# A change to a kernel

A Trainium2 kernel in Tile. Each change is traced through the code before it is run; then its result is given, and at the end why.

## The inputs

From the reference program:

~~~python
D_MODEL = 2048
BATCH = 1
SEQ = 512
DEPTH = 1
N_META = 16
CHUNK = 128
PAD = CHUNK - N_META
A_HEADS = 8
A_DK = 64
A_DV = 2 * A_DK
Q_W = A_HEADS * 2 * A_DK
V_W = A_HEADS * A_DV
D_SSM = D_MODEL
S_HEADDIM = 64
S_HEADS = D_SSM // S_HEADDIM
S_GROUPS = 4
S_HPG = S_HEADS // S_GROUPS
S_STATE = 128
S_CONV = 4
CONV_DIM = D_SSM + 2 * S_GROUPS * S_STATE
SPLIT_SIZES = [Q_W, Q_W, V_W, V_W, D_SSM, CONV_DIM, S_HEADS, D_MODEL, D_MODEL]
P_IN = sum(SPLIT_SIZES)
SPLIT_IDX = [int(v) for v in np.cumsum(SPLIT_SIZES)[:-1]]
EPS = 1e-6
NEG = -1e30
kernel_name = 'hybrid_diffattn_ssd_gated_merge'
_first_inputs = setup_inputs
_narrow_inputs = setup_inputs
~~~

The reference program's inputs, by name, type and shape:

~~~text
x: float32 [1, 512, 2048]
meta: float32 [16, 2048]
norm_g: float32 [1, 2048]
w_in: float32 [1, 2048, 13344]
conv_w: float32 [1, 4, 3072]
conv_b: float32 [1, 3072]
dt_bias: float32 [1, 32]
a_log: float32 [1, 32]
d_skip: float32 [1, 32]
ssm_norm_g: float32 [1, 2048]
lam_q1: float32 [1, 64]
lam_k1: float32 [1, 64]
lam_q2: float32 [1, 64]
lam_k2: float32 [1, 64]
subln_g: float32 [1, 128]
w_br_attn: float32 [1, 1024, 2048]
w_br_ssm: float32 [1, 2048, 2048]
w_out: float32 [1, 2048, 2048]
final_g: float32 [2048]
~~~

## The kernel

This version passes the check below. Parts that the changes do not touch are left out, as marked.

~~~python
from contextlib import ExitStack
import numpy as np
import concourse.bass as bass
import concourse.tile as tile
from concourse import mybir
from concourse._compat import with_exitstack
from concourse.masks import make_identity
F32 = mybir.dt.float32
F32R = mybir.dt.float32r
AF = mybir.ActivationFunctionType
ALU = mybir.AluOpType
PSUM = bass.MemoryType.PSUM
DRAM = bass.MemoryType.DRAM
P = 128
D = 2048
S = 512
M = 16
L = S + M
HL = L // 2
KT = D // P
NT = S // P
OUT = (KT, P, S)
EPS = 1e-6
NH = 8
NG = 4
HPG = 8
LAM_INIT = 0.2
FAR = 1e33
MA_FIRST = 4
C_Q, C_K, C_V, C_G, C_Z, C_X = 0, 1024, 2048, 3072, 4096, 6144
C_B, C_C, C_DT, C_MA, C_MS = 8192, 8704, 9216, 9248, 11296
ORDER = ("P1", "P6", "P7", "P4", "P2", "P3", "P5")
ORDER_FIRST = ("P1", "P2")
ORDER_REST = ("P6", "P7", "P4", "P3", "P5")
K_IN = (list(range(8)), list(range(8, 16)))
K_ATT = ([0, 2, 4, 6], [1, 3, 5, 7])
K_OUT = (list(range(0, KT, 2)), list(range(1, KT, 2)))
K_SSM = ([4 * g + j for g in range(NG) for j in range(2)], [4 * g + 2 + j for g in range(NG) for j in range(2)])
def plan():
    def gate(name, i):
        return (name, i, "S", "in", [({"ma": C_MA, "ms": C_MS, "z": C_Z}[name] + 256 * i, 256)])
    jobs = [("kva", 0, "A", "in", [(C_K, P), (C_V, P)]),
            ("ma", 0, "F", "in", [(C_MA, 256)]), ("dt", 0, "F", "dt", [(0, 32)]),
            ("ma", 1, "F", "in", [(C_MA + 256, 256)])]
    for h in range(NH):
        jobs.append(("kv", h, "S", "in", [(C_K + P * h, P), (C_V + P * h, P)]))
        jobs.append(("qg", h, "S", "in", [(C_Q + P * h, P), (C_G + P * h, P)]))
    jobs += [gate("ma", i) for i in range(2, MA_FIRST)]
    for g in range(NG):
        jobs.append(("bc", g, "S", "in", [(C_B + P * g, P), (C_C + P * g, P)]))
    for j in range(8):
        jobs.append(("xs", j, "S", "in", [(C_X + 256 * j, 256)]))
    rest = [("ma", i) for i in range(MA_FIRST, 8)] + [("ms", i) for i in range(8)]
    for g in range(NG):
        jobs += [gate("z", 2 * g), gate("z", 2 * g + 1)]
        for _ in range((2, 2, 2, 6)[g]):
            jobs.append(gate(*rest.pop(0)))
    for i in range(8):
        jobs.append(("ya", i, "F", "att", [(256 * i, 256)]))
    for i in range(8):
        jobs.append(("ys", i, "S", "ssm", [(256 * i, 256)]))
    for i in range(8):
        jobs.append(("out", i, "F" if i == 0 else "S", "out", [(256 * i, 256)]))
    return jobs
def halves(mat):
    return {"in": K_IN, "att": K_ATT, "ssm": K_SSM, "out": K_OUT}[mat]
def pack_weights(mats):
    out = []
    for _, _, form, mat, cols in plan():
# ... lines 70 to 79 left out
        else:
            if mat == "dt":
                w = np.concatenate([w, np.zeros_like(w)])
            kt = 1024 // w.shape[2]
            out.append(w.reshape(-1, kt, P, w.shape[2]).transpose(0, 2, 1, 3).reshape(-1, P, 1024))
    return np.ascontiguousarray(np.concatenate(out, axis=0))
@with_exitstack
def block_kernel(ctx, tc, t_in, out):
    nc = tc.nc
    act, dve, pool, pe, sp = nc.scalar, nc.vector, nc.gpsimd, nc.tensor, nc.sync
    wd = t_in["w_all"]
    jobs = plan()
    const = ctx.enter_context(tc.tile_pool(name="const", bufs=1))
    wp = ctx.enter_context(tc.tile_pool(name="wp", bufs=1))
    xb = ctx.enter_context(tc.tile_pool(name="xb", bufs=1))
    dram = ctx.enter_context(tc.tile_pool(name="dram", bufs=1, space=DRAM))
    pss = ctx.enter_context(tc.tile_pool(name="pss", bufs=1, space=PSUM))
    def side_ps():
        return pss.tile([P, 512], F32, tag="s", bufs=4, name="s_ps")
    def dense_ps():
        return psd.tile([P, 512], F32, tag="d", bufs=ps_bufs, name="d_ps")
    d_ths = dram.tile([KT, P, S], F32, name="d_ths")
    d_tha = dram.tile([KT, P, S], F32, name="d_tha")
    d_t1 = dram.tile([KT, P, S], F32, name="d_t1")
    d_yg = dram.tile([2, 2, P, 8, 256], F32, name="d_yg")
    d_oa = dram.tile([2, 2, P, 4, 256], F32, name="d_oa")
    d_acs = dram.tile([32, S], F32, name="d_acs")
    d_dt = dram.tile([32, L], F32, name="d_dt")
    d_x = dram.tile([24, P, L], F32, name="d_x")
    d_sz = dram.tile([KT, P, S], F32, name="d_sz")
    tiles_of = []
    n_tiles = 0
    for _, _, form, mat, _ in jobs:
        n = 2 if form == "A" else {"att": 2, "dt": 1}.get(mat, 4)
        tiles_of.append(list(range(n_tiles, n_tiles + n)))
        n_tiles += n
    WB = 5
    wt = {}
    wstate = {"next": 0, "done": 0}
    def pump(most=1 << 30):
        while wstate["next"] < min(wstate["done"] + WB, n_tiles, most):
            i = wstate["next"]
            w = wp.tile([P, 1024], F32, tag="w", bufs=WB, name="w")
            sp.dma_start(w, wd[i])
            wt[i] = w
            wstate["next"] += 1
    def release(n=1):
        wstate["done"] += n
        pump()
    def split(src, n=512):
        h = wp.tile([P, 512], F32R, tag="wh", bufs=5, name="wh")
        l = wp.tile([P, 512], F32R, tag="wl", bufs=5, name="wl")
        act.activation(h[:, :n], src, AF.Copy)
        dve.tensor_tensor(l[:, :n], src, h[:, :n].bitcast(F32), ALU.subtract)
        return h, l
    def padd(dst, a, b):
        pool.tensor_tensor(dst, a, b, ALU.add)
    def psub(dst, a, b):
        pool.tensor_tensor(dst, a, b, ALU.subtract)
    def vsub(dst, a, b):
        dve.tensor_tensor(dst, a, b, ALU.subtract)
    def vadd(dst, a, b):
        dve.tensor_tensor(dst, a, b, ALU.add)
    def pmul(dst, a, b):
        pool.tensor_tensor(dst, a, b, ALU.mult)
    tasks, active = [], []
    pace = {"space": 3, "since": 1 << 30, "max": 3, "steps": 1}
    def run_side():
        pace["since"] += 1
        if tasks and len(active) < pace["max"] and pace["since"] >= pace["space"]:
            active.append(tasks.pop(0))
            pace["since"] = 0
        for g in list(active):
            if next(g, 0) is not None:
                active.remove(g)
    def drain():
        while tasks or active:
            run_side()
    xv = {}
    TOK = {"P1": "B11", "P5": "T1", "P6": "T2", "P7": "T3", "P4": "T4", "P2": "B21", "P3": "B22"}
    parity = [0]
    def strassen(ji, width, lo, dst, fin, end=None, first=None):
        mat = jobs[ji][3]
        kp = 4 if mat == "att" else 8
        nu = kp // 4
        st = {}
        def block(b, u):
            at = {"A11": 0, "A21": 1, "A22": 2, "A12": 3}[b] * nu + u
            return wt[tiles_of[ji][at // 2]][:, (at % 2) * 512:(at % 2 + 1) * 512]
        def ahead(b, u):
            return wt[tiles_of[first][("A11", "A12").index(b)]][:, u * 512:(u + 1) * 512]
        def sums(p, u):
            us = slice(u * 512, (u + 1) * 512)
            pump()
            if p == "P6":
                if u == 0:
                    parity[0] ^= 1
                    for i in range(2):
                        st[("S1", "S2")[i]] = wp.tile([P, 1024], F32, tag=("S", "So")[i ^ parity[0]], bufs=1, name="S")
                vadd(st["S1"][:, us], block("A21", u), block("A22", u))
                vsub(st["S2"][:, us], st["S1"][:, us], block("A11", u))
            elif p == "P7":
                vsub(block("A21", u), block("A11", u), block("A21", u))
            elif p == "P3":
                vsub(block("A12", u), block("A12", u), st["S2"][:, us])
        def prep(p, u, block=block):
            pump()
            if p in ("P5", "P6"):
                return split(st["S1" if p == "P5" else "S2"][:, u * 512:(u + 1) * 512])
            r = split(block({"P1": "A11", "P7": "A21", "P4": "A22", "P2": "A12", "P3": "A12"}[p], u))
            if u == nu - 1:
                release(({"P1": 1, "P2": 1} if block == ahead else {"P7": 2, "P4": 1, "P3": 1}).get(p, 0))
            return r
        def ctile(tag):
            st[tag] = wp.tile([P, HL], F32, tag={"u4": "c1"}.get(tag, tag), bufs=1, name=tag)
            return st[tag][:, :width]
        def place(f, n, a, b=None):
            d = dst(f, n)
            for e, i, j in (d if isinstance(d, list) else [(d, width - d.shape[-1], width)]):
                if b is None:
                    act.activation(e, a[:, i:j], AF.Copy)
                else:
                    vadd(e, a[:, i:j], b[:, i:j])
            return d
        def quadrant(f, n, a, b=None):
            d = place(f, n, a, b)
            later(lambda: fin(f, n, d), 0 if end else 1)
        def post(p, ps):
            a = ps[:, :width]
            if p == "P1":
                act.activation(ctile("c1"), a, AF.Copy)
            elif p == "P6":
                vadd(ctile("u2"), a, st["c1"][:, :width])
                if first is not None:
                    quadrant(0, 0, st["u3"])
            elif p == "P7":
                vadd(ctile("u3"), a, st["u2"][:, :width])
            elif p == "P4":
                quadrant(1, 0, a, st["u3"])
            elif p == "P2":
                if first is not None:
                    vadd(ctile("u3"), a, st["c1"][:, :width])
                else:
                    quadrant(0, 0, a, st["c1"])
            elif p == "P3":
                vadd(ctile("u4"), a, st["u2"][:, :width])
                if end:
                    end(0, 1, st["u4"][:, :width])
                    end(1, 1, st["u3"][:, :width])
            else:
                ds = [place(f, 1, a, st[b]) for f, b in ((1, "u3"), (0, "u4"))]
                for f, d in zip((1, 0), ds):
                    later(lambda f=f, d=d: fin(f, 1, d), 0 if end else 1)
        def mm(p, u, h, l):
            if u == 0:
                st["ps"] = dense_ps()
            ps = st["ps"]
            xh, xl = xv[TOK[p]]
            for k in range(4):
                kk = 4 * u + k
                ks = slice(k * P, (k + 1) * P)
                for i, (a, x) in enumerate(((h, xh), (h, xl), (l, xh))):
                    pe.matmul(ps[:, :width], lhsT=a[:, ks], rhs=x[:, kk, lo:lo + width],
                              start=(kk == 0 and i == 0), stop=(kk == kp - 1 and i == 2))
            if u == nu - 1:
                later(lambda: post(p, ps))
        def unit(p, u, part):
            src = ahead if part is ORDER_FIRST else block
            return (lambda: sums(p, u)), (lambda: prep(p, u, src)), (lambda hl: mm(p, u, *hl))
        for part in (ORDER,) if first is None else (ORDER_FIRST, ORDER_REST):
            for p in part:
                for u in range(nu):
                    yield unit(p, u, part)
    def plain(ji, evac, lo=0, width=256, banks=None):
        mat = jobs[ji][3]
        nc_ = len(tiles_of[ji])
        st = {}
        def prep(c, u):
            pump()
            r = split(wt[tiles_of[ji][c]][:, u * 512:(u + 1) * 512])
            if u == 1:
                release(1)
            return r
        def tok(kk):
            if mat in ("att", "out"):
                return ("B11", "B12") if kk % 2 == 0 else ("B21", "B22"), kk // 2
            return ("B11", "B12") if kk < 8 else ("B21", "B22"), kk % 8
        def mm(c, u, h, l):
            first, last = c == 0 and u == 0, c == nc_ - 1 and u == 1
            if first:
                st["b"] = banks() if banks else [dense_ps() for _ in range(4)]
            for f in range(2):
                for n in range(2):
                    b = st["b"][2 * f + n]
                    for k in range(2):
                        q, ki = tok(4 * c + 2 * u + k)
                        xh, xl = xv[q[n]]
                        cs = slice(k * 2 * P + f * P, k * 2 * P + (f + 1) * P)
                        for i, (a, x) in enumerate(((h, xh), (h, xl), (l, xh))):
                            pe.matmul(b[:, :width], lhsT=a[:, cs], rhs=x[:, ki, lo:lo + width],
                                      start=(first and k == 0 and i == 0), stop=(last and k == 1 and i == 2))
                    if last:
                        evac(f, n, b[:, :width])
        for c in range(nc_):
            for u in range(2):
                yield None, (lambda c=c, u=u: prep(c, u)), (lambda hl, c=c, u=u: mm(c, u, *hl))
    SUMS, LOOK = 2, 3
    summed, waiting, posts = [], [], []
    def later(fn, units=1):
        if units == 0:
            fn()
        else:
            posts.append([units, fn])
    def run_posts():
        due, rest = [], []
        for e in posts:
            e[0] -= 1
            (rest if e[0] >= 0 else due).append(e)
        posts[:] = rest
        for _, fn in due:
            fn()
    def run_unit():
        hl, mm, beside, after = waiting.pop(0)
        mm(hl)
        run_posts()
        if after is not None:
            later(after, 6)
        if beside:
            for _ in range(pace["steps"]):
                run_side()
    def prepare():
        prep, *rest = summed.pop(0)
        waiting.append((prep(), *rest))
        if len(waiting) > LOOK:
            run_unit()
    def dense(units, beside=True, after=None, before=None):
        units = list(units)
        for i, (sums, prep, mm) in enumerate(units):
            if len(summed) >= SUMS:
                prepare()
            if before and i in before:
                before[i]()
            if sums:
                sums()
            summed.append((prep, mm, beside, after if i == len(units) - 1 else None))
    def flush_units():
        while summed:
            prepare()
        while waiting:
            run_unit()
    def flush():
        flush_units()
        while posts:
            run_posts()
    job_at = {(j[0], j[1]): ji for ji, j in enumerate(jobs)}
    def cload(name, shape, pl=None):
        t = (pl or const).tile(shape, F32, name=f"c_{name}")
        sp.dma_start(t, t_in[name])
        return t
    def xslot(pl, tag, shape):
        n = shape[0] * shape[1]
        t = pl.tile([P, 8 * (256 if pl is yp else HL)], F32R, tag=tag, bufs={"x": 8, "y": 6}[tag], name=tag)
        return t[:, :n].rearrange("p (k n) -> p k n", k=shape[0])
    def xsplit(dst, src, ks, eng=dve):
        h, l = dst
        act.activation(h[:, ks], src, AF.Copy)
        eng.tensor_tensor(l[:, ks], src, h[:, ks].bitcast(F32), ALU.subtract)
    gn = cload("norm_g", [P, KT])
    actx = ExitStack()
    yp = None
    ps_bufs = 3
    psd = actx.enter_context(tc.tile_pool(name="psd", bufs=1, space=PSUM))
    pso = actx.enter_context(tc.tile_pool(name="pso", bufs=1, space=PSUM))
    xt = actx.enter_context(tc.tile_pool(name="xt", bufs=1))
    gq = actx.enter_context(tc.tile_pool(name="gq", bufs=2))
    stx = ExitStack()
    st0 = stx.enter_context(tc.tile_pool(name="st0", bufs=1))
    xw = [xslot(xb, "x", (1, D))[:, 0].bitcast(F32) for _ in range(2)]
    xw += [xslot(xt, "y", (1, D))[:, 0].bitcast(F32) for _ in range(2)]
    rb = xslot(xt, "y", (2, HL)).bitcast(F32)
    for v in ("B11", "B22", "B21"):
        xv[v] = tuple(xslot(xb, "x", (8, HL)) for _ in range(2))
    xv["B12"] = tuple(xslot(xt, "y", (8, HL)) for _ in range(2))
    mw = wp.tile([P, 1024], F32, tag="S", bufs=1, name="S")
    quad = {v: st0.tile([P, 8, HL], F32, tag="q" + v, name=f"q_{v}") for v in ("B11", "B12", "B21", "B22")}
    QI = {"B11": 0, "B12": 1, "B22": 2, "B21": 3}
    q11, q12, q22, q21 = (quad[v] for v in ("B11", "B12", "B22", "B21"))
    HK = (slice(0, 4), slice(4, 8))
    def quad_load(v):
        for ks in HK:
            sp.dma_start(quad[v][:, ks], t_in["xT"][QI[v], :, ks])
    def token_load(t):
        sp.dma_start(xw[t], t_in["x"][t * P:(t + 1) * P])
# ... lines 373 to 375 left out
    token_load(1)
    quad_load("B11")
    pump(1)
    quad_load("B21")
    pump(2)
    token_load(2)
    token_load(3)
    quad_load("B12")
    pump(4)
    quad_load("B22")
    lv = st0.tile([P, 4, 64], F32, name="lv")
    sp.dma_start(lv, t_in["lam"])
    gat = cload("subln_g", [P, 1])
    ident = const.tile([P, P], F32, name="ident")
    make_identity(nc, ident)
    ones = const.tile([P, 1], F32, name="ones")
    pool.memset(ones, 1.0)
    mhalf = const.tile([P, 8], F32, name="mhalf")
    pool.memset(mhalf, -0.5)
    r5 = const.tile([P, NT + 1], F32, name="r5")
    ss = const.tile([P, NT + 1, 2], F32, name="ss")
    s5 = const.tile([P, NT + 1], F32, name="s5")
    nlam = const.tile([P, 1], F32, name="nlam")
    ls = const.tile([P, 2], F32, name="ls")
    dve.memset(ss, 0.0)
    MC = 2
    def squares(x, at, col, i):
        act.activation(x, x, AF.Square, accum_out=ss[at, col, i:i + 1])
    def token_scale(n):
# ... lines 405 to 418 left out
        for j in range(2):
            c = 2 * n + j + n
            pe.matmul(ps[:, j * P:(j + 1) * P], lhsT=r5[:, c:c + 1].to_broadcast([P, P]), rhs=ident,
                      start=True, stop=True)
        act.activation(rb[:, n, 8:], ps[:, :2 * P], AF.Copy)
        if n == 0:
            ps = side_ps()
            pe.matmul(ps[:, :M], lhsT=r5[:M, MC:MC + 1].to_broadcast([M, P]), rhs=ident[:M, :M],
                      start=True, stop=True)
            act.activation(rb[:, :, :8], ps[:, :M].rearrange("p (n t) -> p n t", n=2), AF.Copy)
    def raw(v, ks):
        g0, n = 8 * (int(v[1]) - 1), int(v[2]) - 1
        for k in range(ks.start, ks.stop):
            q = quad[v][:, k]
            dve.scalar_tensor_tensor(q, q, gn[:, g0 + k:g0 + k + 1], rb[:, n], ALU.mult, ALU.mult)
        xsplit(xv[v], quad[v][:, ks], ks)
    def x_t(v, d, p, m):
        for ks in HK:
            vsub(d[:, ks], p[:, ks], m[:, ks])
            xsplit(xv[v], d[:, ks], ks)
    def late(v, d, p, m):
        xv[v] = tuple(xslot(*((xb, "x") if v == "T1" else (xt, "y")), (8, HL)) for _ in range(2))
        x_t(v, d, p, m)
    def lam():
        for i in range(2):
            dve.tensor_tensor(lv[:, i, :], lv[:, 2 * i, :], lv[:, 2 * i + 1, :], ALU.mult)
        dve.tensor_reduce(ls, lv[:, 0:2, :], mybir.AxisListType.X, ALU.add)
        act.activation(ls, ls, AF.Exp)
        dve.scalar_tensor_tensor(nlam, ls[:, 1:2], -LAM_INIT, ls[:, 0:1], ALU.add, ALU.subtract)
        dve.tensor_scalar(gat, gat, 0.5 * (1.0 - LAM_INIT), None, ALU.mult)
    def natural(t, n):
        return [(t[:, 8 * n:8 * n + 8], 0, 8), (t[:, M + 256 * n:M + 256 * (n + 1)], 8, HL)]
    def gate_job(name, idx, spill):
        th = {}
        def dst(f, n):
            if f not in th:
                th[f] = gq.tile([P, S], F32, tag="gth", bufs=2, name="gth")
            return th[f][:, 256 * n:256 * (n + 1)]
        def fin(f, n, d):
            def squash():
                act.activation(d, d, AF.Tanh, scale=0.5)
                act.activation(d, d, AF.Copy, scale=0.5, bias=0.5)
                if n == 1:
                    sp.dma_start(spill[2 * idx + f], th[f])
            later(squash, 1)
        return strassen(job_at[name, idx], 256, 8, dst, fin)
    def plain_gate(idx):
        th = {}
        def evac(f, n, b):
            if n == 0:
                th[f] = gq.tile([P, S], F32, tag="gth", bufs=2, name="gth")
            d = th[f][:, 256 * n:256 * (n + 1)]
            if f == 0:
                act.activation(d, b, AF.Tanh, scale=0.5)
            else:
                dve.tensor_copy(d, b)
            def squash():
                if f == 1:
                    act.activation(d, d, AF.Tanh, scale=0.5)
                act.activation(d, d, AF.Copy, scale=0.5, bias=0.5)
                if n == 1:
                    sp.dma_start(d_tha[2 * idx + f], th[f])
            later(squash, 2)
        return list(plain(job_at["ma", idx], evac, 8, 256, lambda: [dense_ps() for _ in range(3)] + [side_ps()]))
    sel = const.tile([P, 32], F32, name="sel")
    padd(sel, ident[:, 0:32], ident[:, 32:64])
    for j in (2, 3):
        padd(sel, sel, ident[:, 32 * j:32 * j + 32])
    dtc = st0.tile([P, L], F32, tag="xh", name="xh")
    def dt_mm(w):
        for n in range(2):
            ps = side_ps()
            for k in range(KT):
                x = quad[(("B11", "B12") if k < 8 else ("B21", "B22"))[n]]
                j = k % 4
                pe.matmul(ps[32 * j:32 * j + 32, :HL], lhsT=w[:, 32 * k:32 * k + 32], rhs=x[:, k % 8],
# ... lines 495 to 497 left out
        def summed():
            for n in range(2):
                ns = slice(HL * n, HL * (n + 1))
                ps = side_ps()
                pe.matmul(ps[:32, :HL], lhsT=sel, rhs=dtc[:, ns], start=True, stop=True)
                act.activation(dtc[:32, ns], ps[:32, :HL], AF.Copy)
                sp.dma_start(d_dt[:, 8 * n:8 * n + 8], dtc[:32, HL * n:HL * n + 8])
                sp.dma_start(d_dt[:, M + 256 * n:M + 256 * (n + 1)], dtc[:32, HL * n + 8:HL * (n + 1)])
        later(summed, 2)
    def kv_job(hd, tiles, first=None):
        def dst(f, n):
            return natural(tiles["vT" if f else "kT"], n)
        return strassen(job_at["kv", hd], HL, 0, dst, lambda f, n, d: None, first=first)
    def dt_tile():
        pump()
        return wt[tiles_of[job_at["dt", 0]][0]]
    kv0 = {}
    kv0_units = list(kv_job(0, kv0, job_at["kva", 0]))
    ma0, ma1 = plain_gate(0), plain_gate(1)
    def begin():
        token_scale(0)
        raw("B11", HK[0])
    def second():
        token_scale(1)
        raw("B12", HK[0])
    dense(kv0_units[:4] + ma0[:5] + [(None, dt_tile, dt_mm)] + ma0[5:] + ma1 + kv0_units[4:8], before={
        0: begin, 1: lambda: raw("B11", HK[1]), 2: lambda: raw("B21", HK[0]), 3: lambda: raw("B21", HK[1]),
        5: second, 7: lambda: raw("B12", HK[1]), 9: lambda: raw("B22", HK[0]), 11: lambda: raw("B22", HK[1]),
        15: lambda: late("T1", q11, q12, q11), 17: lambda: late("T2", q11, q22, q11),
        20: lam, 22: lambda: late("T3", q12, q22, q12)})
    late("T4", q11, q21, q11)
    stx.close()
    atx = ExitStack()
    ab = atx.enter_context(tc.tile_pool(name="att", bufs=2))
    tb = ab.tile([P, 912], F32, tag="tb", bufs=1, name="tb")
    def qg_job(hd, qT, sg):
        def dst(f, n):
            return (sg if f else qT)[:, 256 * n:256 * (n + 1)]
        def fin(f, n, d):
            if f == 1:
                th = ab.tile([P, 256], F32, tag="gt", bufs=2, name="gt")
                act.activation(th, d, AF.Tanh, scale=0.5)
                later(lambda: dve.scalar_tensor_tensor(d, th, 1.0, d, ALU.add, ALU.mult))
        return strassen(job_at["qg", hd], 256, 8, dst, fin)
    def qk_parts(hd, qT, kT, qs, ks, kl):
        lo_, hi_ = slice(0, 64), slice(64, 128)
        scale = -0.125 * 2.0 ** (hd + 1)
        act.activation(qs[lo_, 0], qT[lo_], AF.Copy, scale=scale)
        act.activation(qs[hi_, 1], qT[hi_], AF.Copy, scale=scale)
        yield
        dve.scalar_tensor_tensor(qs[hi_, 0], qT[lo_], scale, qs[lo_, 0].bitcast(F32), ALU.mult, ALU.subtract)
        dve.scalar_tensor_tensor(qs[lo_, 1], qT[hi_], scale, qs[hi_, 1].bitcast(F32), ALU.mult, ALU.subtract)
        act.activation(ks[lo_, 0], kT[lo_], AF.Copy)
        act.activation(ks[hi_, 1], kT[hi_], AF.Copy)
        yield
        dve.tensor_tensor(kl[lo_], kT[lo_], ks[lo_, 0].bitcast(F32), ALU.subtract)
        dve.tensor_tensor(kl[hi_], kT[hi_], ks[hi_, 1].bitcast(F32), ALU.subtract)
        act.activation(ks[hi_, 0], kT[lo_], AF.Copy)
        act.activation(ks[lo_, 1], kT[hi_], AF.Copy)
        yield
    def attn_rows(hd, i, qs, ks, kl, vt, hs):
        slope = 2.0 ** -(hd + 1)
        n = M + (i + 1) * P
        n0 = min(n, 512)
        to = P * (3 - i)
        if i == 0:
            hs["sm"] = ab.tile([P, 2, NT], F32, tag="sm", bufs=2, name="sm")
            hs["o"] = pso.tile([P, NT, P], F32, tag="o", bufs=1, name="o_ps")
        sm, o_ps = hs["sm"], hs["o"]
        mn = ab.tile([P, 4], F32, tag="mn", bufs=3, name="mn")
        pr, pq = [], {}
        def scores(*maps):
            rows = slice(i * P, (i + 1) * P)
            todo = []
            for m in maps:
                pq[m] = [side_ps(), side_ps() if n > n0 else None]
                todo += [(m, ps, a, b) for ps, a, b in ((pq[m][0], 0, max(n0, 256)), (pq[m][1], n0, n))
                         if ps is not None]
            for m, ps, a, b in todo:
                pe.matmul(ps[:, :b - a], lhsT=qs[:, m, rows], rhs=ks[:, m, a:b], start=True, stop=False)
            for m, ps, a, b in todo:
                ms = slice(64 * m, 64 * m + 64)
                pe.matmul(ps[:, :b - a], lhsT=qs[ms, m, rows], rhs=kl[ms, a:b], start=False, stop=True)
        def biased(m):
            s_ = ab.tile([P, L], F32, tag="sc", bufs=SC, name="sc")
            dve.tensor_tensor_reduce(out=s_[:, :n0], in0=pq[m][0][:, :n0], in1=tb[:, to:to + n0], scale=1.0,
                                     scalar=FAR, op0=ALU.add, op1=ALU.min, accum_out=mn[:, m:m + 1])
            if n > n0:
                dve.tensor_tensor_reduce(out=s_[:, n0:n], in0=pq[m][1][:, :n - n0], in1=tb[:, to + n0:to + n], scale=1.0,
                                         scalar=FAR, op0=ALU.add, op1=ALU.min, accum_out=mn[:, 2 + m:3 + m])
            pr.append(s_)
# ... lines 589 to 607 left out
        cc = ab.tile([P, 1], F32, tag="cc", bufs=2, name="cc")
# ... lines 609 to 613 left out
        at = ab.tile([P, 4, P], F32, tag="at", bufs=1, name="at")
        ax = ab.tile([M, P], F32, tag="ax", bufs=1, name="ax")
# ... lines 616 to 628 left out
    def attn_out(hd, sg, hs):
        for _ in range(4):
            yield
        sm, o_ps = hs["sm"], hs["o"]
        ssq = ab.tile([P, NT], F32, tag="ssq", bufs=2, name="ssq")
        r0 = ab.tile([P, NT], F32, tag="r0", bufs=2, name="r0")
        og = ab.tile([P, NT, P], F32, tag="at", bufs=1, name="og")
# ... lines 636 to 654 left out
    def v_tokens(vT, vt):
        ps = side_ps()
        for j in range(4):
            pe.transpose(ps[:, j * P:(j + 1) * P], vT[:, j * P:(j + 1) * P], ident)
        px = side_ps()
        pe.transpose(px[:M, :P], vT[:, 4 * P:], ident)
        yield
        act.activation(vt[:, 0:4, :], ps, AF.Copy)
        act.activation(vt[:M, 4, :], px[:M, :P], AF.Copy)
        yield
    SC = 2
    def head_tasks(hd, qT, kT, vT, vt, sg):
        hs = {}
        qs = ab.tile([P, 2, S], F32R, tag="qs", bufs=1, name="qs")
        ks = ab.tile([P, 2, L], F32R, tag="ks", bufs=1, name="ks")
        kl = ab.tile([P, L], F32R, tag="kl", bufs=1, name="kl")
        tasks.append(v_tokens(vT, vt))
        tasks.append(qk_parts(hd, qT, kT, qs, ks, kl))
        for i in range(NT):
            tasks.append(attn_rows(hd, i, qs, ks, kl, vt, hs))
        tasks.append(attn_out(hd, sg, hs))
    for hd in range(NH):
        qT = ab.tile([P, S], F32, tag="qT", bufs=1, name="qT")
        kT = ab.tile([P, L], F32, tag="kT", bufs=1, name="kT")
        vT = ab.tile([P, L], F32, tag="vT", bufs=1, name="vT")
        vt = ab.tile([P, 5, P], F32, tag="vt", bufs=1, name="vt")
        sg = (ab.tile([P, S], F32, tag="sg", bufs=1, name="sg") if hd % 2 else
              gq.tile([P, S], F32, tag="gth", bufs=2, name="sg"))
# ... lines 683 to 691 left out
        dense(qg_job(hd, qT, sg), after=lambda a=(hd, qT, kT, vT, vt, sg): head_tasks(*a))
# ... lines 693 to 697 left out
    with tc.tile_pool(name="conv", bufs=2) as sb:
# ... lines 699 to 702 left out
        def conv(raw, ft):
            v = sb.tile([P, L], F32, tag="cv", bufs=3, name="cv")
            th = sb.tile([P, L], F32, tag="cth", bufs=2, name="cth")
            def taps():
                for j in (2, 1, 0):
                    dve.scalar_tensor_tensor(v, raw[:, j:j + L], cw[:, ft, j:j + 1], v, ALU.mult, ALU.add)
            def gated():
                dve.scalar_tensor_tensor(v, th, 1.0, v, ALU.add, ALU.mult)
                sp.dma_start(d_x[ft], v)
# ... lines 712 to 715 left out
        def conv_job(ji, fts):
            raws = {}
            def dst(f, n):
                if f not in raws:
                    raws[f] = sb.tile([P, L + 3], F32, tag="raw", bufs=4, name="raw")
                    pool.memset(raws[f][:, 0:3], 0.0)
                return natural(raws[f][:, 3:], n)
            def fin(f, n, d):
                if n == 1:
                    later(lambda: conv(raws[f], fts[f]), f)
            return strassen(ji, HL, 0, dst, fin)
# ... lines 727 to 732 left out
    ssc = sctx.enter_context(tc.tile_pool(name="ssc", bufs=1))
    sb = sctx.enter_context(tc.tile_pool(name="ssd", bufs=2))
    tri = ssc.tile([P, P], F32, name="tri")
# ... lines 736 to 743 left out
    dtx = sb.tile([P, 8 * P], F32, tag="mm", bufs=2, name="mm")[:32, :L]
    sp.dma_start(dtx, d_dt)
    dtk = ssc.tile([P, 5, 32], F32, name="dtk")
    acs = ssc.tile([P, 5, 32], F32, name="acs")
    eac = ssc.tile([P, 5, 32], F32, name="eac")
    dec = ssc.tile([P, 5, 32], F32, name="dec")
    dds = ssc.tile([P, 5, 32], F32, name="dds")
# ... lines 751 to 760 left out
    act.activation(e5, e5, AF.Exp, scale=-1.0)
# ... lines 762 to 789 left out
    acT = sb.tile([P, 8 * P], F32, tag="mm", bufs=2, name="mm")[:32, :S]
    act.activation(acT, ps[:32, :], AF.Copy)
    sp.dma_start(d_acs, acT)
    def z_job(idx):
        th, sz = {}, {}
        def dst(f, n):
            if f not in sz:
                sz[f] = gq.tile([P, S], F32, tag="gth", bufs=2, name="gth")
            return sz[f][:, 256 * n:256 * (n + 1)]
        def fin(f, n, d):
            t = sb.tile([P, 256], F32, tag="zt", bufs=1, name="zt")
            def gated():
                dve.scalar_tensor_tensor(d, t, 1.0, d, ALU.add, ALU.mult)
                if n == 1:
                    sp.dma_start(d_sz[2 * idx + f], sz[f])
            act.activation(t, d, AF.Tanh, scale=0.5)
            later(gated)
        return strassen(job_at["z", idx], 256, 8, dst, fin)
    def ssd_group(g):
        hs = slice(g * HPG, (g + 1) * HPG)
        fs_ = slice(4 * g, 4 * g + 4)
        def bc(ap2):
            return ap2.unsqueeze(2).to_broadcast([ap2.shape[0], HPG, 64])
        def v3(ap2):
            return ap2.rearrange("p (h d) -> p h d", h=HPG)
        def load(c):
# ... lines 816 to 818 left out
            r["x"] = sb.tile([P, 4, P], F32, tag="lx", bufs=2, name="lx")
            r["bc"] = sb.tile([P, 2, P], F32, tag="lb", bufs=2, name="lb")
# ... lines 821 to 823 left out
            if c > 0:
                r["mm"] = sb.tile([P, HPG, P], F32, tag="mm", bufs=2, name="mm")
                sp.dma_start(r["mm"], d_acs[hs, (c - 1) * P:c * P].unsqueeze(0).to_broadcast([P, HPG, P]))
                r["ea"] = sb.tile([P, 4, P], F32, tag="ea", bufs=1, name="ea")
# ... lines 828 to 832 left out
        def chunk(c):
# ... lines 834 to 851 left out
            if c < NT:
                btok = sb.tile([P, P], F32, tag="btok", bufs=1, name="btok")
                act.activation(btok[:n], pb[:n, 0:P], AF.Copy)
            if c > 0:
                cbm = sb.tile([P, P], F32, tag="cbm", bufs=1, name="cbm")
                dve.tensor_tensor(cbm, pb[:, P:2 * P], tri, ALU.mult)
                xdt = sb.tile([P, 512], F32, tag="xdt", bufs=1, name="xdt")
                dve.tensor_tensor(v3(xdt), v3(ps), bc(dtk[:, c, hs]), ALU.mult)
            if c < NT:
                xdd = sb.tile([P, 512], F32, tag="xdd", bufs=1, name="xdd")
# ... lines 862 to 873 left out
            if c > 0:
                gz = sb.tile([P, 4, P], F32, tag="lz", bufs=2, name="lz")
# ... lines 876 to 881 left out
            if c < NT:
                st_ps = side_ps()
                pe.matmul(st_ps, lhsT=btok[:n], rhs=xdd[:n], start=True, stop=True)
                s_new = sb.tile([P, 512], F32, tag="state", bufs=2, name="state")
# ... lines 886 to 889 left out
            if c > 0:
                y = sb.tile([P, 512], F32, tag="y", bufs=1, name="y")
# ... lines 892 to 914 left out
            pq = pso.tile([P, P], F32, tag="o", bufs=1, name="n_ps")
            pe.matmul(pq[:, 0:1], lhsT=y[:, :P], rhs=ones, start=True, stop=True)
            yield
            sq = sb.tile([P, 1], F32, tag="sq", bufs=2, name="sq")
# ... lines 919 to 921 left out
            pr = pso.tile([P, P], F32, tag="o", bufs=1, name="n_ps")
# ... lines 923 to 933 left out
    oq = {}
    def att_quarter(v):
        s_ = xslot(xb, "x", (8, 256))
        xatt[v] = (s_[:, 0:4], s_[:, 4:8])
        for o in (slice(0, 2), slice(2, 4)):
            xsplit(xatt[v], oq[v][:, o], o)
    xatt = {}
    pace["space"] = 10
    order = [j[:2] for j in jobs]
    rest = order[order.index(("z", 0)):order.index(("ya", 0))]
    for name, i in rest[:-1]:
        if name == "z":
            dense(z_job(i), after=(lambda g=i // 2: ssd_group(g)) if i % 2 else None)
        else:
            dense(gate_job(name, i, d_tha if name == "ma" else d_ths))
    drain()
    sctx.close()
    yst = actx.enter_context(tc.tile_pool(name="yst", bufs=1))
    for v, (kh, t) in (("B11", (0, 0)), ("B12", (0, 1)), ("B21", (1, 0)), ("B22", (1, 1))):
        oq[v] = yst.tile([P, 4, 256], F32, name=f"oq{v}")
        sp.dma_start(oq[v], d_oa[kh, t])
    name, i = rest[-1]
    dense(gate_job(name, i, d_ths), before={8 + j: (lambda v=v: att_quarter(v))
                                            for j, v in enumerate(("B11", "B12", "B21", "B22"))})
    flush()
    xv.update(xatt)
    actx.close()
    ps_bufs = 4
    psd = ctx.enter_context(tc.tile_pool(name="psd2", bufs=1, space=PSUM))
    yp = ctx.enter_context(tc.tile_pool(name="yp", bufs=1))
    gp = ctx.enter_context(tc.tile_pool(name="gp", bufs=2))
    def mtile(name):
        return yp.tile([P, 8, 256], F32, tag="m", bufs=4, name=name)
    def ya_job(idx):
        t = {}
        def evac(f, n, b):
            if n == 0:
                t[f] = gp.tile([P, S], F32, tag=("cth", "cv")[idx % 2], bufs=2, name="cth")
                sp.dma_start(t[f], d_tha[2 * idx + f])
            d = t[f][:, 256 * n:256 * (n + 1)]
            dve.tensor_tensor(d, b, d, ALU.mult)
            if n == 1:
                sp.dma_start(d_t1[2 * idx + f], t[f])
        return plain(job_at["ya", idx], evac)
    def ys_job(idx, mq):
        t = {}
        def dst(f, n):
            if f not in t:
                t[f] = (gp.tile([P, S], F32, tag="cth", bufs=2, name="cth"),
                        gp.tile([P, S], F32, tag="cv", bufs=2, name="cv"))
                sp.dma_start(t[f][0], d_ths[2 * idx + f])
                sp.dma_start(t[f][1], d_t1[2 * idx + f])
            return mq[f, n][:, idx]
        def fin(f, n, d):
            ns = slice(256 * n, 256 * (n + 1))
            pmul(d, d, t[f][0][:, ns])
            vadd(d, d, t[f][1][:, ns])
        return strassen(job_at["ys", idx], 256, 0, dst, fin)
    xy = {v: tuple(xslot(yp, "y", (8, 256)) for _ in range(2)) for v in ("B11", "T1", "T2")}
    def ssm_operands():
        parts = [slice(0, 4), slice(4, 8)]
        qs = []
        for kh, t in ((0, 0), (0, 1), (1, 1), (1, 0)):
            qs.append(mtile("yq"))
            for o in parts:
                sp.dma_start(qs[-1][:, o], d_yg[kh, t][:, o])
                yield
        y11, y12, y22, y21 = qs
        for v, d, (p, m) in (("B11", y11, (None, None)), ("T1", y11, (y12, y11)), ("T2", y11, (y22, y11)),
                             ("T3", y12, (y22, y12)), ("T4", y11, (y21, y11)), ("B21", y21, (None, None)),
                             ("B22", y22, (None, None))):
            if v not in xy:
                xy[v] = tuple(xslot(xb, "x", (8, 256)) for _ in range(2))
            for o in parts:
                if p is not None:
                    (psub if v in ("T3", "T2") else vsub)(d[:, o], p[:, o], m[:, o])
                xsplit(xy[v], d[:, o], o)
                yield
    prep_ys = ssm_operands()
    tasks.append(prep_ys)
    for i in range(8):
        dense(ya_job(i))
    flush()
    drain()
    xv.update(xy)
    mq = {fn: mtile(f"mq{fn[0]}{fn[1]}") for fn in ((1, 1), (1, 0), (0, 0), (0, 1))}
    m11, m12, m21, m22 = mq[0, 0], mq[0, 1], mq[1, 0], mq[1, 1]
    xo = {}
    def out_operand(v, *parts):
        if v not in xo:
            xo[v] = tuple(xslot(yp, "y", (8, 256)) if v in ("B11", "B12", "B21", "T4") else xslot(xb, "x", (8, 256))
                          for _ in range(2))
        d, p, m = {"B11": (m11, None, None), "B12": (m12, None, None), "B21": (m21, None, None),
                   "B22": (m22, None, None), "T1": (m11, m12, m11), "T2": (m11, m22, m11),
                   "T3": (m12, m22, m12), "T4": (m11, m21, m11)}[v]
        for o in parts:
            if p is not None:
                (psub if v in ("T2", "T3") else vsub)(d[:, o], p[:, o], m[:, o])
            xsplit(xo[v], d[:, o], o, pool if v == "B22" and o.start == 0 and p is None else dve)
    QV = ("B11", "B12", "B21", "B22")
    early = {7 + 2 * j: (lambda v=v: out_operand(v, slice(0, 3), slice(3, 6))) for j, v in enumerate(QV)}
    for i in range(8):
        dense(ys_job(i, mq), before=early if i == 7 else None)
    flush()
    for v in QV:
        out_operand(v, slice(6, 8))
    xv.update(xo)
    def late_operand(v):
        out_operand(v, slice(0, 4), slice(4, 8))
        xv[v] = xo[v]
    fg = cload("final_g", [P, KT], gp)
    sqa = gp.tile([P, 2, 256], F32, tag="cv", bufs=2, name="sqa")
    sqs = gp.tile([P, 2, 256], F32, tag="cv", bufs=2, name="sqs")
    pool.memset(sqa, 0.0)
    res = []
    def out_job(idx):
        xr = []
        for f in range(2):
            xr.append(gp.tile([P, 2, 256], F32, tag="cth", bufs=2, name="xr"))
# ... lines 1053 to 1055 left out
        def dst(f, n):
            if len(res) <= idx // 2:
                res.append(yp.tile([P, 4, S], F32, tag="m", bufs=4, name="res"))
            return res[-1][:, 2 * (idx % 2) + f, 256 * n:256 * (n + 1)]
        add = vadd if idx == 7 else padd
        def finish(f, n, d, at=1):
            ft = 2 * idx + f
            sq = sqs[:, (f + n) % 2]
            def summed():
                add(sqa[:, n], sqa[:, n], sq)
                act.activation(d, d, AF.Copy, scale=fg[:, ft:ft + 1])
                if idx == 7 and f == 0:
                    final(n)
            later(lambda: act.activation(sq, d, AF.Square), at if idx < 7 else 0)
            later(summed, at + 1 if idx < 7 else 0)
        def residual(f, n, d):
            add(d, d, xr[f][:, n])
        def fin(f, n, d):
            if idx < 7 or n == 0:
                residual(f, n, d)
            later(lambda: finish(f, n, d), 0 if idx == 7 else 1)
        def evac(f, n, b):
            d = dst(f, n)
            vadd(d, b, xr[f][:, n])
            finish(f, n, d, 1 + 2 * f)
# ... lines 1081 to 1083 left out
    def final(n):
        fr = gp.tile([P, 2], F32, tag="fr", bufs=2, name="fr")
        rf = (gp if n == 0 else wp).tile([P, HL], F32, tag=("rf", "c1")[n], bufs=1, name="rf")[:, :256]
# ... lines 1087 to 1095 left out
        act.activation(rf, pb[:, :256], AF.Copy)
        def scale(q, a, b, eng):
            r = res[q][:, a:b, 256 * n:256 * (n + 1)]
            eng.tensor_tensor(r, r, rf.unsqueeze(1).to_broadcast([P, b - a, 256]), ALU.mult)
            sp.dma_start(out[4 * q + a:4 * q + b, :, 256 * n:256 * (n + 1)].rearrange("f p t -> p f t"), r)
# ... lines 1101 to 1109 left out
    early = {0: {0: "T1", 2: "T2", 4: "T3"}, 1: {1: "T4"}}
    for i in range(8):
        dense(out_job(i), before={k: (lambda v=v: late_operand(v)) for k, v in early.get(i, {}).items()})
# ... lines 1113 to 1139 left out
def kernel(**inputs):
# ... lines 1141 to 1144 left out
    for name, a in _laid_out(inputs).items():
        arrays[f"in_{name}"] = a
        t_in[name] = nc.dram_tensor(f"in_{name}", a.shape, mybir.dt.from_np(a.dtype), kind="ExternalInput").ap()
    out = nc.dram_tensor("out_0", OUT, F32, kind="ExternalOutput").ap()
# ... lines 1149 to 1153 left out
~~~

## The check

Each version is built for the chip and then run in the instruction-level simulator with its race detector on. The run must end, and the outputs must be finite and agree with the reference within bounds. A version can fail by a data race, a semaphore race, a deadlock, NaN or inf, wrong values, a read of memory that it has not written, or a refusal by the build. The simulator fills memory that was never written with NaN and refuses most reads of bytes that still belong to an earlier tile. Tile gives a tile its slot at its first write; tiles of one tag take their slots in the order in which the code first writes them, while other ready work may be reordered; a deadlock over slots is found when the kernel is built.

## Change 1, to the kernel above

~~~diff
--- before.py
+++ after.py
@@ -32,6 +32,7 @@
 ORDER = ("P1", "P6", "P7", "P4", "P2", "P3", "P5")
 ORDER_FIRST = ("P1", "P2")
 ORDER_REST = ("P6", "P7", "P4", "P3", "P5")
+ORDER_LAST = ("P1", "P2", "P6", "P7", "P4", "P3", "P5")
 K_IN = (list(range(8)), list(range(8, 16)))
 K_ATT = ([0, 2, 4, 6], [1, 3, 5, 7])
 K_OUT = (list(range(0, KT, 2)), list(range(1, KT, 2)))
@@ -83,10 +84,23 @@
             kt = 1024 // w.shape[2]
             out.append(w.reshape(-1, kt, P, w.shape[2]).transpose(0, 2, 1, 3).reshape(-1, P, 1024))
     return np.ascontiguousarray(np.concatenate(out, axis=0))
+class InOrder:
+    def __init__(self, tc, engine):
+        self.tc, self.engine, self.last = tc, engine, None
+    def __getattr__(self, name):
+        op = getattr(self.engine, name)
+        def issue(*args, **kw):
+            r = op(*args, **kw)
+            if self.last is not None:
+                self.tc.add_manual_dep(r.ins, self.last, mybir.DependencyInfo(
+                    mybir.DependencyClass.NoSync, mybir.DependencyReason.DATA), reason="in order")
+            self.last = r.ins.name
+            return r
+        return issue
 @with_exitstack
 def block_kernel(ctx, tc, t_in, out):
     nc = tc.nc
-    act, dve, pool, pe, sp = nc.scalar, nc.vector, nc.gpsimd, nc.tensor, nc.sync
+    act, dve, pool, pe, sp = (InOrder(tc, nc.scalar), InOrder(tc, nc.vector), InOrder(tc, nc.gpsimd), InOrder(tc, nc.tensor), InOrder(tc, nc.sync))
     wd = t_in["w_all"]
     jobs = plan()
     const = ctx.enter_context(tc.tile_pool(name="const", bufs=1))
@@ -158,7 +172,7 @@
     xv = {}
     TOK = {"P1": "B11", "P5": "T1", "P6": "T2", "P7": "T3", "P4": "T4", "P2": "B21", "P3": "B22"}
     parity = [0]
-    def strassen(ji, width, lo, dst, fin, end=None, first=None):
+    def strassen(ji, width, lo, dst, fin, end=None, first=None, order=ORDER):
         mat = jobs[ji][3]
         kp = 4 if mat == "att" else 8
         nu = kp // 4
@@ -229,7 +243,7 @@
             else:
                 ds = [place(f, 1, a, st[b]) for f, b in ((1, "u3"), (0, "u4"))]
                 for f, d in zip((1, 0), ds):
-                    later(lambda f=f, d=d: fin(f, 1, d), 0 if end else 1)
+                    later(lambda f=f, d=d: fin(f, 1, d), 0 if end else 3 - 2 * f)
         def mm(p, u, h, l):
             if u == 0:
                 st["ps"] = dense_ps()
@@ -246,7 +260,7 @@
         def unit(p, u, part):
             src = ahead if part is ORDER_FIRST else block
             return (lambda: sums(p, u)), (lambda: prep(p, u, src)), (lambda hl: mm(p, u, *hl))
-        for part in (ORDER,) if first is None else (ORDER_FIRST, ORDER_REST):
+        for part in (order,) if first is None else (ORDER_FIRST, ORDER_REST):
             for p in part:
                 for u in range(nu):
                     yield unit(p, u, part)
@@ -303,7 +317,7 @@
         mm(hl)
         run_posts()
         if after is not None:
-            later(after, 6)
+            later(after, 4)
         if beside:
             for _ in range(pace["steps"]):
                 run_side()
@@ -357,7 +371,7 @@
     xw = [xslot(xb, "x", (1, D))[:, 0].bitcast(F32) for _ in range(2)]
     xw += [xslot(xt, "y", (1, D))[:, 0].bitcast(F32) for _ in range(2)]
     rb = xslot(xt, "y", (2, HL)).bitcast(F32)
-    for v in ("B11", "B22", "B21"):
+    for v in ("B11", "B21", "B22"):
         xv[v] = tuple(xslot(xb, "x", (8, HL)) for _ in range(2))
     xv["B12"] = tuple(xslot(xt, "y", (8, HL)) for _ in range(2))
     mw = wp.tile([P, 1024], F32, tag="S", bufs=1, name="S")
@@ -448,7 +462,7 @@
         dve.tensor_scalar(gat, gat, 0.5 * (1.0 - LAM_INIT), None, ALU.mult)
     def natural(t, n):
         return [(t[:, 8 * n:8 * n + 8], 0, 8), (t[:, M + 256 * n:M + 256 * (n + 1)], 8, HL)]
-    def gate_job(name, idx, spill):
+    def gate_job(name, idx, spill, order=ORDER):
         th = {}
         def dst(f, n):
             if f not in th:
@@ -461,7 +475,7 @@
                 if n == 1:
                     sp.dma_start(spill[2 * idx + f], th[f])
             later(squash, 1)
-        return strassen(job_at[name, idx], 256, 8, dst, fin)
+        return strassen(job_at[name, idx], 256, 8, dst, fin, order=order)
     def plain_gate(idx):
         th = {}
         def evac(f, n, b):
@@ -542,18 +556,18 @@
     def qk_parts(hd, qT, kT, qs, ks, kl):
         lo_, hi_ = slice(0, 64), slice(64, 128)
         scale = -0.125 * 2.0 ** (hd + 1)
+        act.activation(ks[lo_, 0], kT[lo_], AF.Copy)
+        act.activation(ks[hi_, 1], kT[hi_], AF.Copy)
         act.activation(qs[lo_, 0], qT[lo_], AF.Copy, scale=scale)
         act.activation(qs[hi_, 1], qT[hi_], AF.Copy, scale=scale)
-        yield
-        dve.scalar_tensor_tensor(qs[hi_, 0], qT[lo_], scale, qs[lo_, 0].bitcast(F32), ALU.mult, ALU.subtract)
-        dve.scalar_tensor_tensor(qs[lo_, 1], qT[hi_], scale, qs[hi_, 1].bitcast(F32), ALU.mult, ALU.subtract)
-        act.activation(ks[lo_, 0], kT[lo_], AF.Copy)
-        act.activation(ks[hi_, 1], kT[hi_], AF.Copy)
         yield
         dve.tensor_tensor(kl[lo_], kT[lo_], ks[lo_, 0].bitcast(F32), ALU.subtract)
         dve.tensor_tensor(kl[hi_], kT[hi_], ks[hi_, 1].bitcast(F32), ALU.subtract)
         act.activation(ks[hi_, 0], kT[lo_], AF.Copy)
         act.activation(ks[lo_, 1], kT[hi_], AF.Copy)
+        yield
+        dve.scalar_tensor_tensor(qs[hi_, 0], qT[lo_], scale, qs[lo_, 0].bitcast(F32), ALU.mult, ALU.subtract)
+        dve.scalar_tensor_tensor(qs[lo_, 1], qT[hi_], scale, qs[hi_, 1].bitcast(F32), ALU.mult, ALU.subtract)
         yield
     def attn_rows(hd, i, qs, ks, kl, vt, hs):
         slope = 2.0 ** -(hd + 1)
@@ -953,7 +967,7 @@
         oq[v] = yst.tile([P, 4, 256], F32, name=f"oq{v}")
         sp.dma_start(oq[v], d_oa[kh, t])
     name, i = rest[-1]
-    dense(gate_job(name, i, d_ths), before={8 + j: (lambda v=v: att_quarter(v))
+    dense(gate_job(name, i, d_ths, ORDER_LAST), before={8 + j: (lambda v=v: att_quarter(v))
                                             for j, v in enumerate(("B11", "B12", "B21", "B22"))})
     flush()
     xv.update(xatt)
@@ -1000,15 +1014,20 @@
                 yield
         y11, y12, y22, y21 = qs
         for v, d, (p, m) in (("B11", y11, (None, None)), ("T1", y11, (y12, y11)), ("T2", y11, (y22, y11)),
-                             ("T3", y12, (y22, y12)), ("T4", y11, (y21, y11)), ("B21", y21, (None, None)),
-                             ("B22", y22, (None, None))):
+                             ("T3", y12, (y22, y12)), ("T4", y11, (y21, y11))):
             if v not in xy:
                 xy[v] = tuple(xslot(xb, "x", (8, 256)) for _ in range(2))
             for o in parts:
                 if p is not None:
-                    (psub if v in ("T3", "T2") else vsub)(d[:, o], p[:, o], m[:, o])
+                    vsub(d[:, o], p[:, o], m[:, o])
                 xsplit(xy[v], d[:, o], o)
                 yield
+        yq.update(B21=y21, B22=y22)
+    def ssm_late(v, o):
+        if v not in xv or xv[v] is not xy.get(v):
+            xv[v] = xy[v] = tuple(xslot(xb, "x", (8, 256)) for _ in range(2))
+        xsplit(xy[v], yq[v][:, o], o)
+    yq = {}
     prep_ys = ssm_operands()
     tasks.append(prep_ys)
     for i in range(8):
@@ -1021,19 +1040,21 @@
     xo = {}
     def out_operand(v, *parts):
         if v not in xo:
-            xo[v] = tuple(xslot(yp, "y", (8, 256)) if v in ("B11", "B12", "B21", "T4") else xslot(xb, "x", (8, 256))
+            xo[v] = tuple(xslot(yp, "y", (8, 256)) if v in ("B11", "B12", "T3", "T4") else xslot(xb, "x", (8, 256))
                           for _ in range(2))
         d, p, m = {"B11": (m11, None, None), "B12": (m12, None, None), "B21": (m21, None, None),
                    "B22": (m22, None, None), "T1": (m11, m12, m11), "T2": (m11, m22, m11),
                    "T3": (m12, m22, m12), "T4": (m11, m21, m11)}[v]
         for o in parts:
             if p is not None:
-                (psub if v in ("T2", "T3") else vsub)(d[:, o], p[:, o], m[:, o])
-            xsplit(xo[v], d[:, o], o, pool if v == "B22" and o.start == 0 and p is None else dve)
+                vsub(d[:, o], p[:, o], m[:, o])
+            xsplit(xo[v], d[:, o], o)
     QV = ("B11", "B12", "B21", "B22")
     early = {7 + 2 * j: (lambda v=v: out_operand(v, slice(0, 3), slice(3, 6))) for j, v in enumerate(QV)}
+    soon = {1 + 2 * j + k: (lambda v=v, k=k: ssm_late(v, slice(4 * k, 4 * k + 4)))
+            for j, v in enumerate(("B21", "B22")) for k in range(2)}
     for i in range(8):
-        dense(ys_job(i, mq), before=early if i == 7 else None)
+        dense(ys_job(i, mq), before=soon if i == 0 else early if i == 7 else None)
     flush()
     for v in QV:
         out_operand(v, slice(6, 8))
~~~

### Trace

1. Diff, in order.
   - `ORDER_LAST`: new order constant.
   - `InOrder`: chains each engine's instructions by NoSync edges.
   - `strassen`: takes `order`.
   - P5 post: `fin` delay becomes `3 - 2 * f` (1 for f=1, 3 for f=0).
   - `later(after, 4)`, was 6.
   - B21 and B22 creation swapped (tag `x`).
   - `gate_job` takes `order`.
   - `qk_parts`: ks/kl first, the low part of qs last.
   - Last gate uses `ORDER_LAST`.
   - B21/B22 of ys move from the task to `ssm_late`, with `yq` new.
   - `out_operand`: B21 goes to tag `x`, T3 to tag `y`; pool is dropped.

2. `InOrder`. The edge goes from the new instruction to the previous one's name, the same direction as an edge to `ins` from later ones. Could it close a cycle? It can where a first write needs a slot whose last reader comes later and itself depends on the blocked queue. The slot reuses below are tested for that.

3. Timing of `later`. `run_unit` does `mm`, then `run_posts`. An entry appended in `mm` at unit t with count n fires at t+n; one appended inside `run_posts` fires at t+n+1. `dense` keeps 5 units pending, so at `before[i]` in a full pipeline units up to i-5 have run.

4. `after` with 4. It is appended after `run_posts` at t and fires at t+5. `v_tokens` reads vT at t+5; the next kv job (units t+1 to t+14) first writes vT at the P4 post, t+9. `qk_parts` starts at t+8, reads kT at t+8 and t+9, and kT is rewritten at the P2 post, t+11. Both reads come first. In `qk_parts`, `ks[lo_, 0]` and `ks[hi_, 1]` are written before the kl subtract reads them, and qs high before its low part. The yields of `attn_rows` are left out; nothing is concluded from them.

5. Last gate with P1, P2, P6, P7, P4, P3, P5. P2 needs A12, tile 3 of the job: `pump` allows done+5, with the previous job fully released, so tile 3 is loaded. P2 reads A12 before P3 overwrites it. P2's post reads c1, written by P1. Its `gth` tile is first written at unit 4. The previous job's f=1 `squash` and DMA also fall at unit 4, but were appended at unit 2, so they are emitted first. The f=0 tile is finished at unit 6, and the second new tile comes at unit 10. No cycle.

6. `att_quarter` at i=8 to 11. Units 0 to 3 have run by then, so B11 and B21 (4 slots of tag `x`) are free for four quarters. Held.

7. `ssm_late`. On the first call `xv["B21"]` is the attention tuple and `xy.get` gives None, so it allocates; on the second call they are the same tuple. `yq` is filled at the end of the generator, before `drain()` returns. The ya jobs are flushed, so their 4 slots are free. P2 of ys 0 is unit 8; the writes come at i=1 to 4. y21 and y22 are read before mq's first write at unit 8. Each slice is written before use.

8. `out_operand` slots. In ys job 7: B11 at i=7 (units 0 to 2 run) takes xy B11; B12 at i=9 (units to 4) takes T2, freed at unit 3, given a free pool of slots; B21 at i=11 takes T3, freed at unit 5; B22 at i=13 takes T4, freed at unit 7. In out: `x` holds B21, B22, T1, T2 = 8. `y` holds B11, B12, T3 = 6, and T4 needs B12's two. T4 is emitted after the units of job 0, which read B12. Their splits are already emitted and their banks already held, so TensorE reaches them without ScalarE or VectorE getting past T4. That resolves it.

9. P5's new delay, per user. qg: f=0 does nothing. ys: fin(0,1) at unit 4 of the next job, with its buffers refilled at 10. Out jobs: `sq = sqs[:, (f + n) % 2]` is one scratch row shared by quadrants. Is each Square consumed by `summed` before the next Square on that row?

10. Job idx<7, units counted from its start. (1,0): post 8, fin 10, finish 12, Square 14, summed 15, row 1. (0,0): post 10, Square 16, summed 17, row 0. (1,1): post 14, fin 16, finish 18, Square 20, summed 21, row 0. (0,1): fin at 14+3+1=18, finish 20, Square 22, summed 23, row 1. The next ordinary job's (1,0) Square is at 28. Clear for jobs 1 to 5. Job 0's evacuations finish at units 8 to 11, also clear.

11. Job 6 into job 7. No flush lies between them in `for i in range(8): dense(out_job(i), ...)`. Job 6's (0,1) has Square at job 7's unit 8 and summed at unit 9. Job 7's delays are zero: `later(lambda: finish(f, n, d), 0 if idx == 7 else 1)`, and `at if idx < 7 else 0`. Its P4 ends at unit 7, so its post runs at unit 8. `quadrant(1, 0)` is immediate where `end` is set; the call is in left-out lines of `out_job`, though the `end` branches, the n=0 test in `fin` and `final(n)` fit only that. Then residual, Square and summed are all emitted there, on row (1+0)%2 = 1.

12. Order inside unit 8: job 6's Square was appended at unit 6, P4's post at unit 7. So row 1 gets job 6's square, then job 7's (1,0) square, which is added to `sqa[:, 0]`. At unit 9 job 6's `summed` does `add(sqa[:, n], sqa[:, n], sq)` with n=1 and reads job 7's square. Feature tile 12's squares for the second 256 tokens are lost; tile 15's squares of the first 256 tokens are added instead. With the old delay, job 6's Square and summed fell at units 6 and 7, before unit 8.

13. Does tracking catch it? Tile orders accesses as the code writes them: no race and no NaN, just the overwritten row consumed. One sixteenth of the sum of squares for half the tokens belongs to other data. The difference of two such sums is roughly a percent of the total, about half that in the scale. The high/low operand splits suggest bounds tighter than this, though the bounds are not printed.

14. Weighing. The slot reuses close, with some doubt about in-order blocking in left-out generators. The clobbered `sqs` row follows from the printed delays on every schedule. The forecast is finite but wrong outputs; the doubt lies in the check's tolerance and the left-out `strassen` call of job 7.

Verdict before the run: it gives wrong values (chance of passing: 27 in 100).

### Result

The version passed the check.

## Why change 1 passed

A near version deadlocked:

~~~text
DeadlockException: Deadlock detected!
Tile w_1751 (needed by I-1752, InstDMACopy from kernel.py::136) is waiting for a slot of tag 'w' (without tag= or offset=, a tile's tag is its name) of pool 'wp' (bufs=5); all of that tag's slots are held by w_1278, w_1434, w_1436, w_1475, w_1562.
Tile kT_1295 (needed by I-1614, InstTensorTensor from kernel.py::92) is waiting for a slot of tag 'kT' (without tag= or offset=, a tile's tag is its name) of pool 'att' (bufs=1); all of that tag's slots are held by kT_881.
If the tiles on a line above must be live at the same time, raise bufs= for their tag or give some of them another tag.
[cut]
~~~

From that version to this one (the hunks that bear on the fault; 11 others are left out):

~~~diff
--- before.py
+++ after.py
@@ -100,5 +101,5 @@
 def block_kernel(ctx, tc, t_in, out):
     nc = tc.nc
-    act, dve, pool, pe, sp = (InOrder(tc, nc.scalar), InOrder(tc, nc.vector), nc.gpsimd, InOrder(tc, nc.tensor), nc.sync)
+    act, dve, pool, pe, sp = (InOrder(tc, nc.scalar), InOrder(tc, nc.vector), InOrder(tc, nc.gpsimd), InOrder(tc, nc.tensor), InOrder(tc, nc.sync))
     wd = t_in["w_all"]
     jobs = plan()
@@ -317,5 +318,5 @@
         run_posts()
         if after is not None:
-            later(after, 6)
+            later(after, 4)
         if beside:
             for _ in range(pace["steps"]):
@@ -556,11 +557,8 @@
         lo_, hi_ = slice(0, 64), slice(64, 128)
         scale = -0.125 * 2.0 ** (hd + 1)
+        act.activation(ks[lo_, 0], kT[lo_], AF.Copy)
+        act.activation(ks[hi_, 1], kT[hi_], AF.Copy)
         act.activation(qs[lo_, 0], qT[lo_], AF.Copy, scale=scale)
         act.activation(qs[hi_, 1], qT[hi_], AF.Copy, scale=scale)
-        yield
-        dve.scalar_tensor_tensor(qs[hi_, 0], qT[lo_], scale, qs[lo_, 0].bitcast(F32), ALU.mult, ALU.subtract)
-        dve.scalar_tensor_tensor(qs[lo_, 1], qT[hi_], scale, qs[hi_, 1].bitcast(F32), ALU.mult, ALU.subtract)
-        act.activation(ks[lo_, 0], kT[lo_], AF.Copy)
-        act.activation(ks[hi_, 1], kT[hi_], AF.Copy)
         yield
         dve.tensor_tensor(kl[lo_], kT[lo_], ks[lo_, 0].bitcast(F32), ALU.subtract)
@@ -568,4 +566,7 @@
         act.activation(ks[hi_, 0], kT[lo_], AF.Copy)
         act.activation(ks[lo_, 1], kT[hi_], AF.Copy)
+        yield
+        dve.scalar_tensor_tensor(qs[hi_, 0], qT[lo_], scale, qs[lo_, 0].bitcast(F32), ALU.mult, ALU.subtract)
+        dve.scalar_tensor_tensor(qs[lo_, 1], qT[hi_], scale, qs[hi_, 1].bitcast(F32), ALU.mult, ALU.subtract)
         yield
     def attn_rows(hd, i, qs, ks, kl, vt, hs):
~~~

The riskiest reuse is `kT`, a single slot (`bufs=1`). Let t be the last unit of `qg`. The next `kv` job first writes the new `kT` in its P2 post at t+11: `quadrant(0, 0, a, st["c1"])`, a VectorE `vadd`. `run_posts()` precedes `run_side()` in `run_unit`.

With `later(after, 4)`, `v_tokens` can start at t+5 and `qk_parts` at t+8. The reordered `qk_parts` reads old `kT` at t+8 and t+9, so every reader precedes the write in both chained queues.

In the near version, `later(after, 6)` gives t+7 and t+10, and the old order reads `kT` at t+11 and t+12. That fits the message: `kT_1295`, needed by an InstTensorTensor, waits for `kT_881`. The message does not name the blocked readers. Likely they are the VectorE subtracts of `qk_parts`, which sit behind the waiting `vadd` on the `InOrder` chain. The five held `w` slots are likely a consequence, since their splits queue on the same engine.

By this count the smaller delay alone clears the cycle, and the new read order adds margin; neither was run alone. The original kernel has the late order too, but its engines were unchained, so the scheduler could move the reads forward. The deciding rule comes from the code and the message: on a chained queue, all readers of a one-slot tile that sit on the queue of its next first write, or depend on work behind it there, must be emitted before that write.

On a chip. No chip run of this version is shown, and a pass in the simulator leaves that open.

The trace in hindsight. Step 4 reached the real risk with correct counts. Steps 11 to 14 carried the wrong forecast. Their unit counts recount correctly: job 6's Square at job 7's unit 8, `summed` at unit 9, job 7's (1,0) Square between them on row 1, if job 7 passes `end`, as the n==0 test in `fin` implies. The passing version has those lines.

The unchecked assumption was step 13's "The high/low operand splits suggest bounds tighter than this". Step 13's own estimate was about a percent of the sum of squares and half that in the scale; no printed bound makes that a failure. Either the error fits the bounds or the call avoids it; no run shows which. The printed text says only "agree with the reference within bounds", so the size of the error deserved more weight than its existence.

Step 3 holds. At a `before[i]` hook one unit is in `summed` and three are in `waiting`; unit i, appended next, makes the five pending, so units up to i-5 have run.

To carry over. When engine queues are chained in emission order, count for each one-slot tile the unit of its last read and of the next first write, including the order of `run_posts` and `run_side`. When a found overwrite perturbs only a small share of a norm, size the error against the check before forecasting wrong values.
